# A change to a kernel

A Trainium2 kernel in raw Bass. Each change is traced through the code before it is run; then its result is given, and at the end why.

## The inputs

From the reference program:

~~~python
D_MODEL = 1024
BATCH = 1
SEQ = 512
DEPTH = 1
DEC_BATCH = 8
DEC_SEQ = 1
PAST_LEN = 4096
PAGE_SIZE = 128
A_HEADS = 8
A_HEAD_DIM = 64
A_WIDTH = A_HEADS * A_HEAD_DIM
DECAY_RANK = 64
ICLR_RANK = 64
GATE_RANK = 128
GN_EPS = 64e-5
B_HEADS = 8
B_HEAD_DIM = 64
B_WIDTH = B_HEADS * B_HEAD_DIM
Q_BLOCK = 128
SHIFT_COLS = 3 * A_WIDTH + DECAY_RANK + ICLR_RANK + GATE_RANK
FOX_COLS = 3 * B_WIDTH + B_HEADS
GATE_COLS = 2 * D_MODEL
IN_COLS = SHIFT_COLS + FOX_COLS + GATE_COLS
A_SPLITS = [A_WIDTH, 2 * A_WIDTH, 3 * A_WIDTH, 3 * A_WIDTH + DECAY_RANK, 3 * A_WIDTH + DECAY_RANK + ICLR_RANK]
PEER_HEADS = 8
PEER_N_KEYS = 128
PEER_N_EXPERTS = PEER_N_KEYS * PEER_N_KEYS
PEER_TOPK = 16
PEER_QDIM = 256
PEER_HALF = PEER_QDIM // 2
PEER_BLOCK = 128
DN_ALPHA = (2.0 * DEPTH) ** 0.25
DN_BETA = (8.0 * DEPTH) ** -0.25
LN_EPS = 1e-5
kernel_name = 'rwkv7_fox_peer_hybrid_step'
~~~

The reference program's inputs, by name, type and shape:

~~~text
x_prompt: float32 [1, 512, 1024]
x_sample: float32 [8, 1, 1024]
cache_k: float32 [1, 320, 128, 8, 64]
cache_v: float32 [1, 320, 128, 8, 64]
cache_logf: float32 [1, 320, 128, 8]
state_wkv: float32 [1, 8, 8, 64, 64]
state_shift: float32 [1, 8, 1792]
page_table: int32 [8, 32]
c_prompt: float32 [1, 1024]
c_sample: float32 [8, 1024]
w_ada: float32 [1, 1024, 6144]
b_ada: float32 [1, 6144]
w_in: float32 [1, 1024, 5384]
mu_shift: float32 [1, 1792]
w0: float32 [1, 512]
w2_decay: float32 [1, 64, 512]
a0: float32 [1, 512]
a2_iclr: float32 [1, 64, 512]
g2_gate: float32 [1, 128, 512]
k_k: float32 [1, 512]
k_a: float32 [1, 512]
r_k: float32 [1, 8, 64]
ln_x_w: float32 [1, 512]
ln_x_b: float32 [1, 512]
b_forget: float32 [1, 8]
w_up_a: float32 [1, 512, 1024]
w_up_b: float32 [1, 512, 1024]
w_o: float32 [1, 1024, 1024]
ln1_g: float32 [1, 1024]
ln1_b: float32 [1, 1024]
peer_wq: float32 [1, 1024, 2048]
peer_keys1: float32 [1, 128, 128]
peer_keys2: float32 [1, 128, 128]
peer_u: float32 [1, 16384, 1024]
peer_v: float32 [1, 16384, 1024]
ln2_g: float32 [1, 1024]
ln2_b: float32 [1, 1024]
~~~

## The kernel

This version passes the check below. Parts that the changes do not touch are left out, as marked.

~~~python
from contextlib import ExitStack
import numpy as np
import concourse.bass as bass
from concourse import mybir
P = 128
D = 1024
KD = D // P
T = 512
NT = T // P
NS = 8
TT = T + NS
H = 8
HD = 64
W = H * HD
NC = W // P
SHIFT = 3 * W + 64 + 64 + 128
MS = SHIFT // P
QCOL, KCOL, VCOL, FCOL = SHIFT, SHIFT + W, SHIFT + 2 * W, SHIFT + 3 * W
GCOL = FCOL + H
IN_COLS = GCOL + 2 * D
PAGES = 32
PAGE = 128
POOL = 320
RING = 8
C = 64
NCH = T // C
NG = NCH // 2
LEVELS = 6
PH = 8
KEYS = 128
TOP = 16
SLOTS = PH * TOP
ALPHA = 2.0 ** 0.25
LN_EPS = 1e-5
GN_EPS = 64e-5
DECAY = float(np.exp(-0.5))
SCALE = HD ** -0.5
NEG = -1.0e30
LOW = -3.0e38
CONST = {}
# ... lines 41 to 46 left out
CONST_COLS = _at
CONST_B = CONST["causal"][0]
CONST_C = CONST["headones"][0]
PAR = {}
# ... lines 51 to 55 left out
PAR_ROWS = _at
def constants():
    c = np.zeros((P, CONST_COLS), np.float32)
    p = np.arange(P)
    def put(name, value):
        at, n = CONST[name]
        c[:value.shape[0], at:at + n] = value
# ... lines 63 to 75 left out
    rows = np.zeros((NS + 1, NS + 1, P))
    for n in range(NS + 1):
        rows[n, n] = 1.0
# ... lines 79 to 81 left out
    return c
(LOAD, PROJ, SAMPLE, FOX, PRE, STATE, CHAIN, MIX, OUT, QUERY, PEER) = range(11)
def place_buffers(buffers, limit):
    placed = {}
    for name, n, a, b in sorted(buffers, key=lambda x: -(x[1] + 3200 * (x[3] - x[2]))):
        at, moved = 0, True
        while moved:
            moved = False
            for o, (oat, on, oa, ob) in placed.items():
                if not (b < oa or ob < a) and at < oat + on and oat < at + n:
                    at, moved = oat + on, True
        placed[name] = (at, n, a, b)
        assert at + n <= limit, (name, at + n, limit)
    return placed
BUFFERS = [
    ("const", CONST_B, LOAD, PEER), ("const_b", CONST_C - CONST_B, LOAD, FOX),
    ("const_c", CONST_COLS - CONST_C, PRE, MIX), ("par", PAR_ROWS + 24, LOAD, MIX), ("c_t", KD * 9, LOAD, OUT),
    ("stats", 16, LOAD, PEER), ("eps", 2, LOAD, PEER),
    ("x_rows", NT * D, LOAD, LOAD), ("xs_rows", D, LOAD, LOAD), ("c_rows", 2 * D, LOAD, LOAD),
    ("par_rows", P, LOAD, LOAD), ("shift_rows", SHIFT, LOAD, LOAD), ("shift_t", MS * NS, LOAD, PROJ),
    ("logf_rows", 2 * D, LOAD, LOAD), ("prefix", 2 * D, LOAD, LOAD), ("page_tot", 64, LOAD, LOAD),
    ("ada_t", 16 * 9, LOAD, PROJ), ("ada_rows", 2 * 512, LOAD, LOAD), ("h_t", KD * TT, LOAD, MIX), ("w_f", KD * H, LOAD, PROJ),
    ("wring0", 4096, LOAD, QUERY), ("wring1", 4096, LOAD, QUERY),
    ("mix", MS * TT, PROJ, MIX), ("prev", MS * TT, PROJ, PROJ), ("z9", MS * 9, PROJ, PROJ),
    ("shift_out", 512, PROJ, SAMPLE),
# ... lines 107 to 118 left out
    ("so_rows", W, STATE, MIX), ("vm", 2 * W, CHAIN, CHAIN),
    ("g", 2 * H * P, CHAIN, CHAIN), ("bkn", 2 * NC * P, CHAIN, CHAIN), ("uv", 3 * W, CHAIN, CHAIN),
    ("inv", 2 * NC * C, CHAIN, CHAIN), ("inv_t", 2 * NC * C, CHAIN, CHAIN), ("y", 2 * NC * C, CHAIN, CHAIN),
    ("xt", 2 * NC * C, CHAIN, CHAIN), ("r_sb", NC * C, CHAIN, CHAIN), ("state", NC * C, CHAIN, CHAIN),
    ("o_t", NC * TT, CHAIN, MIX),
    ("n1", NC * TT, MIX, MIX), ("n2", NC * TT, MIX, MIX), ("mixed", KD * TT, MIX, OUT), ("sg", 2 * TT, MIX, MIX),
    ("sgs", KD * NS, MIX, MIX),
    ("x2", NT * D, OUT, OUT), ("xs2", D, OUT, OUT), ("an", 4 * D, OUT, OUT), ("bc", 4 * D, OUT, PEER),
    ("lng", 4 * D, OUT, PEER), ("x1", 5 * D, OUT, PEER), ("h2", 5 * D, OUT, PEER), ("g2s", D, OUT, PEER),
    ("h2_t", KD * TT, OUT, QUERY), ("key_t", 2 * P, OUT, PEER), ("key_rows", 2 * P, OUT, OUT),
    ("qp", 16 * TT, QUERY, PEER), ("ta", 2048, QUERY, PEER), ("tb", 2048, QUERY, PEER),
    ("idx", 5 * SLOTS, QUERY, PEER), ("coef", 5 * SLOTS, QUERY, PEER), ("top", 1552, QUERY, PEER),
    ("rows", RING * D, PEER, PEER), ("diag", RING * P, PEER, PEER), ("stage", 4 * RING, PEER, PEER),
    ("ids_row", NS * PAGES, LOAD, CHAIN), ("ids_col", 2, LOAD, LOAD), ("svalue", 32, STATE, STATE),
    ("so_col", 32, STATE, STATE), ("idx_f", SLOTS, QUERY, PEER), ("idx_s", NS, PEER, PEER),
    ("coef_s", NS * NS, PEER, PEER), ("zero", P, PEER, PEER), ("gelu", 288, PEER, PEER),
]
def psum_jobs():
    jobs = []
    def ring(*names):
        jobs.extend((n, None) for n in names)
    def fixed(bank, name):
        jobs.append((name, bank))
# ... lines 142 to 156 left out
    fixed(7, "lora_s")
    fixed(6, "iclr_s")
    ring(*[f"{x}{c}" for x in ("dec", "iclr", "gate") for c in range(NC)])
    ring(*[f"norm{c}" for c in range(NC)], "norm_s", *[f"bonus{c}" for c in range(NC)], "bonus_s")
    ring(*[f"svec{i}" for i in range(6)], "so")
    for gp in range(NG):
        for n in (2 * gp, 2 * gp + 1):
            ring(f"bk{n}", f"gm{n}_0", f"gm{n}_1")
        for m in (range(0, 3) if gp == 0 else range(2 * gp + 1, 2 * gp + 3)):
            ring(f"vw{m}")
# ... lines 167 to 174 left out
    ring("state", f"vt{NG - 1}")
    ring(*[f"mean{c}" for c in range(NC)], "mean_s", *[f"var{c}" for c in range(NC)], "var_s")
    for br in "AB":
        fixed(6, f"gs{br}")
        fixed(7, f"us{br}")
        ring(*[f"{x}{br}{m}" for m in range(KD) for x in ("g", "u")])
    ring("keys", *[f"{x}{j}" for j in range(8) for x in ("an", "ab")])
    ring(*[f"wo{u}_{t}" for u in range(2) for t in range(NT + 1)])
    ring(*[f"h2{t}_{u}" for t in range(NT) for u in range(2)], "h2s")
    fixed(7, "pqs")
    for m in range(16):
        ring(f"pq{m}")
        if m in (4, 8, 12, 15):
            ring(f"s0_{(m - 1) // 4}")
# ... lines 189 to 197 left out
    for name, bank in jobs:
# ... lines 199 to 203 left out
def hybrid_step(nc, x_prompt, x_sample, cache_k, cache_v, cache_logf, state_wkv, state_shift, page_table,
                c_prompt, c_sample, w_ada, b_ada, w_in, mu_shift, w0, w2_decay, a0, a2_iclr, g2_gate,
                k_k, k_a, r_k, ln_x_w, ln_x_b, b_forget, w_up_a, w_up_b, w_o, ln1_g, ln1_b,
                peer_wq, peer_keys1, peer_keys2, peer_u, peer_v, ln2_g, ln2_b, consts, scratch, scratch_o,
                y_prompt, y_sample, new_k_prompt, new_v_prompt, new_logf_prompt, new_wkv_prompt, new_shift_prompt,
                new_k_sample, new_v_sample, new_logf_sample, new_wkv_sample, new_shift_sample):
    F32 = mybir.dt.float32
    I32 = mybir.dt.int32
    U32 = mybir.dt.uint32
    ALU = mybir.AluOpType
    ACT = mybir.ActivationFunctionType
    AX = mybir.AxisListType
    OFF = bass.IndirectOffsetOnAxis
    ds = bass.ds
    JOB = psum_jobs()
    limit = (nc.sbuf_usable_end - nc.sbuf_base - 64) // 4
    PLACE = place_buffers(BUFFERS, limit)
    ctx = ExitStack()
    with ctx:
        ctx.enter_context(nc.allow_non_contiguous_dma(reason="a page's index a partition"))
        arena = ctx.enter_context(nc.sbuf_tensor("arena", [P, limit], F32))
        bank_of = [ctx.enter_context(nc.psum_tensor(f"bank{i}", [P, 512], F32)) for i in range(8)]
        def sem(name):
            return ctx.enter_context(nc.semaphore(name))
        def buf(name):
            at, n, _, _ = PLACE[name]
            return arena[:, at:at + n]
        def const(name):
            at, n = CONST[name]
            part, base = ("const", 0) if at < CONST_B else ("const_b", CONST_B) if at < CONST_C else ("const_c", CONST_C)
            return buf(part)[:, at - base:at - base + n]
        ident, ones, iota = const("ident"), const("ones"), const("iota")
        rows = const("rows").rearrange("p (n q) -> p n q", n=NS + 1)
        eye = const("eye").rearrange("p (b t) -> p b t", b=NS)
        stats = buf("stats")
        par = buf("par")[:, 0:PAR_ROWS]
        par_more = buf("par")[:, PAR_ROWS:PAR_ROWS + 24]
        one_minus_mu, one_minus_ka = par_more[:, 0:MS], par_more[:, MS:MS + NC]
        def param(name, a=0, b=None):
            at, n = PAR[name]
            return par[:, at + a:at + (n if b is None else b)]
        def blocks(name, n):
            return buf(name).rearrange("p (n x) -> p n x", n=n)
        h_t = blocks("h_t", KD)
        c_t = blocks("c_t", KD)
# ... lines 249 to 258 left out
        def sm(a, b):
            return buf("small")[:, a:b]
# ... lines 261 to 273 left out
        an, bc, lng = buf("an"), blocks("bc", 4), blocks("lng", 4)
# ... lines 275 to 282 left out
        phase_end = sem("phase_end")
# ... lines 284 to 306 left out
        so_in = sem("so_in")
        wkv_stored = sem("wkv_stored")
        an_in = sem("an_in")
        key_in = sem("key_in")
        x2_in = sem("x2_in")
        lng_in = sem("lng_in")
        y_ready = sem("y_ready")
# ... lines 314 to 350 left out
        OUTPUTS = [0]
        TURN = {-1: 0}
# ... lines 353 to 355 left out
        wada = w_ada.rearrange("l (k p) n -> (l p) k n", p=P)
        win = w_in.rearrange("l (k p) n -> (l p) k n", p=P)
        WEIGHTS = [(f"ada{j}", [(wada[:, :, 512 * j:512 * (j + 1)], 0, 512)]) for j in range(4)]
        WEIGHTS += [("q", [(win[:, :, QCOL:QCOL + W], 0, 512)]), ("k", [(win[:, :, KCOL:KCOL + W], 0, 512)]),
                    ("v", [(win[:, :, VCOL:VCOL + W], 0, 512)])]
        WEIGHTS += [(f"z{j}", [(win[:, :, 512 * j:min(512 * (j + 1), SHIFT)], 0, min(512, SHIFT - 512 * j))])
                    for j in range(4)]
        for br, up in (("A", w_up_a), ("B", w_up_b)):
            wup = up.rearrange("l (k p) n -> (l p) k n", p=P)
            g0 = GCOL + (D if br == "B" else 0)
            WEIGHTS += [(f"{br}{j}", [(win[:, :, g0 + 256 * j:g0 + 256 * (j + 1)], 0, 256),
                                      (wup[:, :, 256 * j:256 * (j + 1)], 2048, 256)]) for j in range(4)]
        WEIGHTS += [(f"an{j}", [(wada[:, :, 2 * D + 512 * j:2 * D + 512 * (j + 1)], 0, 512)]) for j in range(8)]
        wov = w_o.rearrange("l (k p) n -> (l p) k n", p=P)
        WEIGHTS += [(f"wo{j}", [(wov[:, :, 512 * j:512 * (j + 1)], 0, 512)]) for j in range(2)]
        wqv = peer_wq.rearrange("l (k p) n -> (l p) k n", p=P)
        WEIGHTS += [(f"wq{j}", [(wqv[:, :, 512 * j:512 * (j + 1)], 0, 512)]) for j in range(4)]
        WJOB = {name: i for i, (name, _) in enumerate(WEIGHTS)}
        def arrivals(i):
            return 16 * sum(len(parts) for j, (_, parts) in enumerate(WEIGHTS[:i + 1]) if j % 2 == i % 2)
        def slot(i, at, k, n):
            return wring[i % 2][:, at:at + k * n].rearrange("p (k n) -> p k n", k=k)
        def full(e, job):
            bank, n = JOB[job]
            e.wait_ge(bank_full[bank], n + 1)
        def read(e, job):
            bank, n = JOB[job]
            e.wait_ge(bank_free[bank], n + 1)
        def bank(job):
            return bank_of[JOB[job][0]]
        def make_link(e, step):
            count = [0]
            def link(ins, job=None, signal=None, at=None):
                if job is not None:
                    ins.then_inc(bank_free[JOB[job][0]], 1)
                    e.wait_ge(bank_free[JOB[job][0]], JOB[job][1] + 1)
                elif signal is not None:
                    ins.then_inc(signal, 1)
                    e.wait_ge(signal, at)
                else:
                    count[0] += 1
                    ins.then_inc(step, 1)
                    e.wait_ge(step, count[0])
            def in_loop(i, turns, per):
                first, k = count[0], [0]
                count[0] += turns * per
                def link_in_loop(ins, wait=True):
                    k[0] += 1
                    assert k[0] <= per
                    ins.then_inc(step, 1)
                    if wait:
                        e.wait_ge(step, i * per + (first + k[0]))
                return link_in_loop
            link.in_loop = in_loop
            return link
        def end_phase(e, phase):
            e.drain().then_inc(phase_end, 1)
            e.wait_ge(phase_end, 3 * (phase + 1))
        def col(name, n, i=0):
            return buf(name)[:, i:i + n]
# ... lines 416 to 422 left out
        def _(sp):
            def load(dst, src, signal):
                sp.dma_start(dst, src).then_inc(signal, 16)
            def store(dst, src):
                sp.dma_start(dst, src).then_inc(stored, 16)
                OUTPUTS[0] += 16
            def weights(*names):
                for name in names:
                    i = WJOB[name]
                    if i >= 2:
                        full(sp, last_use[WEIGHTS[i - 2][0]])
                    for src, at, n in WEIGHTS[i][1]:
                        load(slot(i, at, src.shape[1], n), src, w_in_slot[i % 2])
# ... lines 436 to 451 left out
            load(buf("bf")[0:8, 0:1], b_forget.rearrange("l h -> h l"), forget_in)
            load(buf("bf")[0:8, 8:16], b_forget.to_broadcast([8, H]), forget_in)
            load(buf("w_f").rearrange("p (k n) -> p k n", k=KD), win[:, :, FCOL:FCOL + H], wf_in)
            load(buf("lora")[0:64, 0:512], w2_decay.rearrange("l r n -> (l r) n"), lora_in)
            load(buf("lora")[64:128, 0:512], a2_iclr.rearrange("l r n -> (l r) n"), lora_in)
            load(buf("lora")[:, 512:1024], g2_gate.rearrange("l r n -> (l r) n"), lora_in)
            weights("ada2", "ada3", "q", "k", "v", "z0", "z1", "z2", "z3", "A0", "A1")
            for u in range(4):
                read(sp, f"shift{u}")
                n = min(4, MS - 4 * u) * P
                store(new_shift_sample.rearrange("l b n -> (l b) n")[:, 512 * u:512 * u + n], buf("shift_out")[0:8, 0:n])
                store(new_shift_prompt.rearrange("l b n -> (l b) n")[:, 512 * u:512 * u + n], buf("shift_out")[8:9, 0:n])
                sp.wait_ge(stored, OUTPUTS[0])
                sp.sem_inc(shift_stored, 1)
            nk = new_k_prompt.rearrange("l o (t p) h d -> p (l o t) (h d)", p=P)
            nv = new_v_prompt.rearrange("l o (t p) h d -> p (l o t) (h d)", p=P)
            for t in range(NT):
                read(sp, f"krows{t}")
                store(nk[:, t, :], buf("k_rows"))
                sp.wait_ge(stored, OUTPUTS[0])
                sp.sem_inc(krows_out, 1)
            store(nv, v_rows)
# ... lines 474 to 478 left out
            store(new_logf_sample.rearrange("l b o h -> (l b o) h"), f[0:8, T:TT])
            sp.wait_ge(stored, OUTPUTS[0])
            sp.sem_inc(proj_stored, 1)
            sp.wait_ge(phase_end, 3 * (FOX + 1))
            load(buf("const_c"), consts[:, CONST_C:CONST_COLS], masks_in)
            sp.wait_ge(phase_end, 3 * (PRE + 1))
            load(buf("wkv"), state_wkv.rearrange("l b h (e i) j -> (l b h e) (i j)", e=2), state_in)
            for i in range(6):
                read(sp, f"svec{i}")
            load(scratch.rearrange("k b w -> b k w"), buf("snat")[0:8, :].rearrange("b (k w) -> b k w", k=6), heads_out)
            sp.wait_ge(heads_out, 16)
            heads = scratch.rearrange("k b (h n) -> (b h) k n", h=H)
            for e in range(2):
                load(buf("shead")[e:P:2, :].rearrange("p (k n) -> p k n", k=6), heads, heads_in)
            load(buf("svalue"), scratch[4, :, :].rearrange("b (h e n) -> (b h e) n", h=H, e=2), heads_in)
            sp.wait_ge(wkv_ready, 1)
            store(new_wkv_sample.rearrange("l b h (e i) j -> (l b h e) (i j)", e=2), buf("wkv"))
            sp.wait_ge(wkv_ready, 2)
            load(scratch_o.rearrange("b (h e n) -> (b h e) n", h=H, e=2), buf("so_col"), heads_out)
            sp.wait_ge(heads_out, 32)
            load(buf("so_rows")[0:8, :], scratch_o, so_in)
            sp.wait_ge(stored, OUTPUTS[0])
            sp.sem_inc(wkv_stored, 1)
            read(sp, "state")
            store(new_wkv_prompt.rearrange("l o h i j -> i (l o h) j"),
                  buf("y")[0:64, 0:512].rearrange("i (h j) -> i h j", h=H))
            sp.wait_ge(stored, OUTPUTS[0])
            sp.sem_inc(wkv_stored, 1)
            weights("A2", "A3", "B0", "B1", "B2", "B3", "an0", "an1")
            sp.wait_ge(phase_end, 3 * (MIX + 1))
            load(buf("an")[0:9, :], b_ada[:, 2 * D:6 * D].to_broadcast([9, 4 * D]), an_in)
            load(buf("key_rows")[:, 0:P], peer_keys1.rearrange("l n c -> (l n) c"), key_in)
            load(buf("key_rows")[:, P:2 * P], peer_keys2.rearrange("l n c -> (l n) c"), key_in)
            load(buf("x2").rearrange("p (t d) -> p t d", t=NT), x_prompt.rearrange("o (t p) d -> p (o t) d", p=P), x2_in)
            load(buf("xs2")[0:8, :], x_sample.rearrange("b o d -> b (o d)"), x2_in)
            for i, src in enumerate((ln1_g, ln1_b, ln2_g, ln2_b)):
                load(lng[:, i, :], src.to_broadcast([P, D]), lng_in)
            weights(*[f"an{j}" for j in range(2, 8)], "wo0", "wo1", "wq0", "wq1", "wq2", "wq3")
            for t in range(NT + 1):
                sp.wait_ge(y_ready, t + 1)
                if t < NT:
                    store(y_prompt.rearrange("o (t p) d -> p (o t) d", p=P)[:, t, :], h2[:, t, :])
                else:
                    store(y_sample.rearrange("b o d -> b (o d)"), h2[0:8, NT, :])
            sp.wait_ge(stored, OUTPUTS[0])
        @block.gpsimd
        def _(pool):
            pool.wait_ge(ids_in, 32)
            pages_logf = cache_logf.rearrange("l n s h -> (l n) (s h)")
            for t in range(2):
                nc.gpsimd.indirect_dma_start(buf("logf_rows")[:, t * D:(t + 1) * D], None, pages_logf[:, :],
                                             OFF(ap=buf("ids_col")[:, t:t + 1].bitcast(U32), axis=0)).then_inc(logf_in, 16)
            pool.wait_ge(phase_end, 3 * (LOAD + 1))
            ids = buf("ids_row")[0:1, :].bitcast(I32)
            for past, cache in enumerate((cache_k, cache_v)):
# ... lines 534 to 544 left out
            stage = buf("stage").bitcast(U32)
            pool.wait_ge(phase_end, 3 * (QUERY + 1))
            staged = [0]
            def experts(first, passes):
# ... lines 549 to 571 left out
            for kind in range(2):
                use = TURN[NT] + kind
                for b in range(NS):
                    pool.wait_ge(row_free[b], use + 2)
                    nc.gpsimd.indirect_dma_start(gathered[:, b, :], None, tables[kind][:, :],
                                                 OFF(ap=idx_s[:, b:b + 1], axis=0)).then_inc(row_in[b], 16)
        @block.tensor
        def _(pe):
            mm = nc.tensor.matmul
            def begin(job):
                b, n = JOB[job]
                if n:
                    pe.wait_ge(bank_free[b], n)
                return bank_of[b]
            def end(ins, job):
                ins.then_inc(bank_full[JOB[job][0]], 1)
            def weight(name, k, n, at=0):
                i = WJOB[name]
                pe.wait_ge(w_in_slot[i % 2], arrivals(i))
                return slot(i, at, k, n)
            def product(out, pairs, **more):
                for i, (a, b) in enumerate(pairs):
                    ins = mm(out, a, b, start=i == 0, stop=i == len(pairs) - 1, **more)
                return ins
            def turn(out, in_):
                n = in_.shape[0]
                at = in_.start_partition if isinstance(in_.start_partition, int) else in_.start_partition()
                return nc.tensor.transpose(out, in_, ident[at:at + n, at:at + n])
# ... lines 600 to 606 left out
            def turn_ada(j):
                read(pe, f"ada{j}")
                o = begin(f"adat{j}")
                for m in range(4):
                    ins = turn(o[:, 9 * m:9 * m + 9], buf("ada_rows")[0:9, 512 * (j % 2) + P * m:512 * (j % 2) + P * (m + 1)])
                end(ins, f"adat{j}")
# ... lines 613 to 651 left out
            def rows_s(job, w):
                end(product(begin(job)[0:8, 0:w.shape[2]], [(hs[k], w[:, k, :]) for k in range(KD)]), job)
            def columns(job, w, m):
                end(product(begin(job)[:, :], [(w[:, k, P * m:P * (m + 1)], hp[k]) for k in range(KD)]), job)
# ... lines 656 to 756 left out
            def head_sums(name, src):
                for c in range(NC):
                    end(mm(begin(f"{name}{c}")[:, :], const("headones"), src[:, c, 0:T], start=True, stop=True), f"{name}{c}")
                end(mm(begin(f"{name}_s")[:, 0:NC * NS], const("headones"), src[:, :, T:TT], start=True, stop=True), f"{name}_s")
            pe.wait_ge(squares_ready, 1)
            head_sums("norm", t1)
            pe.wait_ge(rk_product, 1)
            head_sums("bonus", buf("bk")[:, 0:NC * TT].rearrange("p (c t) -> p c t", c=NC))
            end_phase(pe, PRE)
            for i in range(6):
                o = begin(f"svec{i}")
# ... lines 768 to 777 left out
            def channels(gp):
                o = begin(f"vt{gp}")
                for n in (2 * gp, 2 * gp + 1):
                    read(pe, f"vo{n}")
                    for c in range(NC):
                        at = 2 * ((n % 2) * NC + c)
                        ins = mm(o[:, at:at + 2], buf("vm")[0:8, W * (n % 2) + P * c:W * (n % 2) + P * (c + 1)],
                                 ident[0:8, 2 * c:2 * c + 2], start=True, stop=True)
                end(ins, f"vt{gp}")
# ... lines 787 to 824 left out
                def small(job, lhs, rhs):
                    o = begin(job)
                    for q, a in pairs:
                        ins = mm(o[a:a + C, C * q:C * (q + 1)], lhs[a:a + C, q, :], rhs[a:a + C, q, :],
                                 start=True, stop=True)
                    end(ins, job)
# ... lines 831 to 897 left out
            pe.wait_ge(key_in, 32)
            o = begin("keys")
            for i in range(2):
                ins = turn(o[:, P * i:P * (i + 1)], buf("key_rows")[:, P * i:P * (i + 1)])
            end(ins, "keys")
            for j in range(8):
                w = weight(f"an{j}", KD, 512)
                end(product(begin(f"an{j}")[0:9, :], [(c_t[:, k, :], w[:, k, :]) for k in range(KD)]), f"an{j}")
                read(pe, f"an{j}")
                end(mm(begin(f"ab{j}")[:, :], rows[0:9, NS, :], an[0:9, 512 * j:512 * (j + 1)], start=True, stop=True),
                    f"ab{j}")
            for u in range(2):
                w = weight(f"wo{u}", KD, 512)
                for t in range(NT + 1):
                    a, n = (P * t, P) if t < NT else (T, NS)
                    end(product(begin(f"wo{u}_{t}")[0:n, :], [(mixed[:, k, a:a + n], w[:, k, :]) for k in range(KD)]),
                        f"wo{u}_{t}")
            for t in range(NT):
# ... lines 916 to 927 left out
            def key_scores(t, groups=range(4)):
                a, n = (P * t, P) if t < NT else (T, NS)
                for gg in groups:
                    o = begin(f"s{t}_{gg}")
                    for i in range(4):
                        m = 4 * gg + i
                        ins = mm(o[0:n, P * i:P * (i + 1)], qp[:, m, a:a + n], key_t[:, m % 2, :], start=True, stop=True)
                    end(ins, f"s{t}_{gg}")
# ... lines 936 to 986 left out
        def _(act):
            link = make_link(act, scalar_step)
            fn = nc.scalar.activation
            def take(job, out, src, func=ACT.Copy, last=True, **more):
                full(act, job)
                link(fn(out, src, func, **more), job=job if last else None)
# ... lines 993 to 1081 left out
                take(f"iclr{c}", iclr[:, c, 0:T], bank(f"iclr{c}")[:, :], ACT.Sigmoid, bias=param("a0", c, c + 1))
            for c in range(NC):
                take(f"gate{c}", gate[:, c, 0:T], bank(f"gate{c}")[:, :])
            act.wait_ge(norm_ready, 1)
            link(fn(buf("t1"), buf("t1"), ACT.Sqrt), signal=pre_acts, at=1)
            act.wait_ge(logs_ready, 1)
            link(fn(buf("sig"), buf("sig"), ACT.Exp, scale=-DECAY), signal=pre_acts, at=2)
            act.wait_ge(logs_ready, 2)
            link(fn(buf("sig"), buf("iclr"), ACT.Exp, scale=-DECAY))
            link(fn(buf("iclr"), buf("iclr"), ACT.Exp, scale=DECAY), signal=pre_acts, at=3)
            end_phase(act, PRE)
            for i in range(6):
                take(f"svec{i}", buf("snat")[0:8, W * i:W * (i + 1)], bank(f"svec{i}")[0:8, :])
            end_phase(act, STATE)
            take("so", o_t[:, :, T:TT], bank("so")[:, 0:NC * NS].rearrange("p (c b) -> p c b", c=NC))
            def channels(gp):
                o = bank(f"vt{gp}")[:, 0:4 * NC].rearrange("p (b c e) -> p e c b", b=2, e=2)
                for e in range(2):
                    part = slice(C * e, C * (e + 1))
                    take(f"vt{gp}", b_out[part, :, T + 2 * gp:T + 2 * gp + 2], o[part, e, :, :], last=e == 1)
# ... lines 1102 to 1133 left out
            for i, br in enumerate("AB"):
# ... lines 1135 to 1142 left out
                take(f"gs{br}", sgs, bank(f"gs{br}")[:, 0:KD * NS], ACT.Sigmoid)
            end_phase(act, MIX)
            take("keys", buf("key_t"), bank("keys")[:, 0:2 * P])
            for j in range(8):
                take(f"ab{j}", bc[:, j // 2, 512 * (j % 2):512 * (j % 2 + 1)], bank(f"ab{j}")[:, :])
            def root(n, count):
                act.wait_ge(var_ready, count)
                link(fn(stats[0:n, 14:15], stats[0:n, 13:14], ACT.Sqrt, bias=eps[0:n, 0:1]), signal=root_ready, at=count)
# ... lines 1151 to 1158 left out
            def key_scores(t, groups=range(4)):
                n = P if t < NT else NS
                if t >= 2:
                    act.wait_ge(top_done, t - 1)
                for gg in groups:
                    take(f"s{t}_{gg}", buf("ta" if t % 2 == 0 else "tb")[0:n, 512 * gg:512 * (gg + 1)],
                         bank(f"s{t}_{gg}")[0:n, :])
            def gate_exp(t):
                n = P if t < NT else NS
                act.wait_ge(gate_ready, t + 1)
                link(fn(coef[0:n, t, :], coef[0:n, t, :], ACT.Exp), signal=gate_exps, at=t + 1)
            def gelu_exp(t):
                act.wait_ge(gelu_arg, t + 1)
                link(fn(gelu[:, 0:SLOTS], gelu[:, 0:SLOTS], ACT.Tanh, scale=0.7978845608028654), signal=gelu_tanh, at=t + 1)
# ... lines 1173 to 1205 left out
        def _(dve):
# ... lines 1207 to 1209 left out
            MUL, ADD, SUB, MAX, MIN = ALU.mult, ALU.add, ALU.subtract, ALU.max, ALU.min
            def along(x, shape, *axes):
                for a in axes:
                    x = x.unsqueeze(a)
                return x.to_broadcast(shape)
# ... lines 1215 to 1255 left out
                    def page_dot(j):
                        dve.wait_ge(page_loaded[j], b * 64 + gg * 16 + 16)
                        tt(pages[:, j, :], pages[:, j, :], qflat[:, ds(b * W, W)], MUL).then_inc(page_product, 1)
                    def page_sum(j):
                        dve.wait_ge(page_product, b * PAGES + gg * RING + (j + 1))
                        red(scores[:, :, ds(b * PAGES + gg * RING + j, 1)].rearrange("p h o -> p (h o)"),
                            pages[:, j, :].rearrange("p (h d) -> p h d", h=H), AX.X, ADD).then_inc(page_free[j], 1)
# ... lines 1263 to 1312 left out
            NR = NT * H
# ... lines 1314 to 1325 left out
            R, K, V = mix[:, 0:NC, :], mix[:, NC:2 * NC, :], mix[:, 2 * NC:3 * NC, :]
# ... lines 1327 to 1353 left out
            def chunked(x, a=0, b=P):
                return x[a:b, :, 0:T].rearrange("p c (n t) -> p c n t", n=NCH)
# ... lines 1356 to 1376 left out
            S = buf("wkv").rearrange("p (i j) -> p i j", j=HD)
            X = buf("wkv_tmp").rearrange("p (i j) -> p i j", j=HD)
# ... lines 1379 to 1444 left out
                link(ts(n1[:, c, :], n1[:, c, :], param("ln_x_w", c, c + 1), param("ln_x_b", c, c + 1), MUL, ADD))
            link(tt(n1, n1, R, ADD))
            link(tt(o_t, n1, gate, MUL), signal=a_ready, at=1)
            for br in "AB":
                for m in range(KD):
                    read(dve, f"g{br}{m}")
                    full(dve, f"u{br}{m}")
# ... lines 1452 to 1463 left out
                else:
                    link(tt(sgs, sgs, o, MUL))
                    link(tt(mixed[:, :, T:TT], mixed[:, :, T:TT], sgs, ADD), job="usB")
            end_phase(dve, MIX)
            dve.wait_ge(an_in, 16)
            for j in range(8):
                full(dve, f"an{j}")
                part = an[0:9, 512 * j:512 * (j + 1)]
                if j // 2 == 2:
                    link(tt(part, part, bank(f"an{j}")[0:9, :], ADD))
                    link(nc.vector.tensor_scalar_add(part, part, 1.0), job=f"an{j}")
                else:
                    link(tt(part, part, bank(f"an{j}")[0:9, :], ADD), job=f"an{j}")
            link(nc.vector.tensor_copy(buf("g2s")[0:8, :], an[0:8, 3 * D:4 * D]))
            dve.wait_ge(x2_in, 32)
            dve.wait_ge(lng_in, 64)
            norms = [0]
            def layer_norm(x, n, i):
                norms[0] += 1
                for u in range(2):
                    link(nc.vector.bn_stats(stats[0:n, 6 * u:6 * u + 6], x[:, 512 * u:512 * (u + 1)]))
                link(nc.vector.bn_aggr(stats[0:n, 12:14], stats[0:n, 0:12]), signal=var_ready, at=norms[0])
                dve.wait_ge(root_ready, norms[0])
                link(nc.vector.reciprocal(stats[0:n, 15:16], stats[0:n, 14:15]))
                link(ts(x, x, stats[0:n, 12:13], stats[0:n, 15:16], SUB, MUL))
                link(tt(x, x, lng[0:n, i, :], MUL))
                return tt(x, x, lng[0:n, i + 1, :], ADD)
            def mod(i, t, n):
                return bc[:, i, :] if t < NT else an[0:8, i * D:(i + 1) * D]
            read(dve, "ab7")
            for u in range(2):
                for t in range(NT + 1):
                    n = P if t < NT else NS
                    full(dve, f"wo{u}_{t}")
                    part = slice(512 * u, 512 * (u + 1))
                    link(tt(x1[0:n, t, part], bank(f"wo{u}_{t}")[0:n, :], mod(0, t, n)[:, part], MUL), job=f"wo{u}_{t}")
            for t in range(NT + 1):
# ... lines 1501 to 1508 left out
            def field(at, n):
                return top[:, at:at + n]
# ... lines 1511 to 1519 left out
            def top16(link, values, indices, src, spare):
                rows = range(src.shape[1])
                steps = (lambda i: nc.vector.max(values[:, i, 0:8], src[:, i, :]),
                         lambda i: nc.vector.max_index(indices[:, i, 0:8], values[:, i, 0:8], src[:, i, :]),
                         lambda i: nc.vector.match_replace(spare[:, i, :], values[:, i, 0:8], src[:, i, :], LOW),
                         lambda i: nc.vector.max(values[:, i, 8:16], spare[:, i, :]),
                         lambda i: nc.vector.max_index(indices[:, i, 8:16], values[:, i, 8:16], spare[:, i, :]))
                for step in steps:
                    dve.sem_inc(sort_tick, 1)
                    for i in rows:
                        link(step(i), wait=i == rows[-1])
            CHOOSE = 30
            def choose_head(link, t, i, head=0):
# ... lines 1533 to 1552 left out
            def gates(t):
                n = P if t < NT else NS
                gate_t = coef[0:n, t, :].rearrange("p (h k) -> p h k", h=PH)
                link(nc.vector.tensor_copy(smax[0:n], gate_t[:, :, 0]), signal=top_done, at=t + 1)
                link(tt(gate_t, gate_t, along(smax[0:n], [n, PH, TOP], 2), SUB), signal=gate_ready, at=t + 1)
                dve.wait_ge(gate_exps, t + 1)
                link(red(ssum[0:n], gate_t, AX.X, ADD))
                link(nc.vector.reciprocal(ssum[0:n], ssum[0:n]))
                link(tt(gate_t, gate_t, along(ssum[0:n], [n, PH, TOP], 2), MUL),
                     signal=idx_ready if t < NT else top_s_ready, at=t + 1 if t < NT else 1)
# ... lines 1563 to 1572 left out
            def gelu_times_gate(x, y, gate_x, count):
                link(tt(y, x, x, MUL))
                link(ts(y, y, 0.044715, 1.0, MUL, ADD))
                link(tt(y, y, x, MUL), signal=gelu_arg, at=count)
                dve.wait_ge(gelu_tanh, count)
                link(stt(y, y, 1.0, x, ADD, MUL))
                return lambda out: stt(out, y, 0.5, gate_x, MUL, MUL)
            def output(t, n):
                for u in range(2):
                    part = slice(512 * u, 512 * (u + 1))
                    job = f"y{t}_{u}" if t < NT else f"ys_{u}"
                    full(dve, job)
                    g2 = bc[:, 3, part] if t < NT else buf("g2s")[0:8, part]
                    link(tt(h2[0:n, t, part], bank(job)[0:n, :], g2, MUL), job=job)
                link(stt(h2[0:n, t, :], x1[0:n, t, :], ALPHA, h2[0:n, t, :], MUL, ADD))
                link(layer_norm(h2[0:n, t, :], n, 2), signal=y_ready, at=t + 1)
# ... lines 1589 to 1636 left out
INPUTS = ["x_prompt", "x_sample", "cache_k", "cache_v", "cache_logf", "state_wkv", "state_shift", "page_table",
# ... lines 1638 to 1640 left out
OUTPUT_SHAPES = [(1, T, D), (NS, 1, D), (1, 1, T, H, HD), (1, 1, T, H, HD), (1, 1, T, H), (1, 1, H, HD, HD),
                 (1, 1, SHIFT), (1, NS, 1, H, HD), (1, NS, 1, H, HD), (1, NS, 1, H), (1, NS, H, HD, HD), (1, NS, SHIFT)]
def kernel(**inputs):
# ... lines 1644 to 1646 left out
    arrays, args = {}, []
    for name in INPUTS:
        a = np.ascontiguousarray(inputs[name])
        arrays[f"in_{name}"] = a
        args.append(nc.dram_tensor(f"in_{name}", a.shape, mybir.dt.from_np(a.dtype), kind="ExternalInput").ap())
    arrays["in_constants"] = constants()
    args.append(nc.dram_tensor("in_constants", (P, CONST_COLS), mybir.dt.float32, kind="ExternalInput").ap())
    args.append(nc.dram_tensor("scratch_heads", (6, NS, W), mybir.dt.float32, kind="Internal").ap())
    args.append(nc.dram_tensor("scratch_out", (NS, W), mybir.dt.float32, kind="Internal").ap())
    for i, shape in enumerate(OUTPUT_SHAPES):
        args.append(nc.dram_tensor(f"out_{i}", shape, mybir.dt.float32, kind="ExternalOutput").ap())
    hybrid_step(nc, *args)
    r = run_bass_kernel_spmd(nc, [arrays], core_ids=[0])
    return tuple(r.results[0][f"out_{i}"] for i in range(len(OUTPUT_SHAPES)))
~~~

## The check

Each version is built for the chip and then run in the instruction-level simulator with its race detector on. The run must end, and the outputs must be finite and agree with the reference within bounds. A version can fail by a data race, a semaphore race, a deadlock, NaN or inf, wrong values, a read of memory that it has not written, or a refusal by the build. The simulator fills memory that was never written with NaN and refuses most reads of bytes that still belong to an earlier tile.

## Change 1, to the kernel above

~~~diff
--- before.py
+++ after.py
@@ -83,7 +83,7 @@
 (LOAD, PROJ, SAMPLE, FOX, PRE, STATE, CHAIN, MIX, OUT, QUERY, PEER) = range(11)
 def place_buffers(buffers, limit):
     placed = {}
-    for name, n, a, b in sorted(buffers, key=lambda x: -(x[1] + 3200 * (x[3] - x[2]))):
+    for name, n, a, b in sorted(buffers, key=lambda x: -(x[1] + 1200 * (x[3] - x[2]) + 2000 * (x[2] <= PRE <= x[3]))):
         at, moved = 0, True
         while moved:
             moved = False
@@ -95,7 +95,7 @@
     return placed
 BUFFERS = [
     ("const", CONST_B, LOAD, PEER), ("const_b", CONST_C - CONST_B, LOAD, FOX),
-    ("const_c", CONST_COLS - CONST_C, PRE, MIX), ("par", PAR_ROWS + 24, LOAD, MIX), ("c_t", KD * 9, LOAD, OUT),
+    ("const_c", CONST_COLS - CONST_C, PRE, MIX), ("par", PAR_ROWS + 24, LOAD, MIX), ("c_t", KD * 9, LOAD, PRE),
     ("stats", 16, LOAD, PEER), ("eps", 2, LOAD, PEER),
     ("x_rows", NT * D, LOAD, LOAD), ("xs_rows", D, LOAD, LOAD), ("c_rows", 2 * D, LOAD, LOAD),
     ("par_rows", P, LOAD, LOAD), ("shift_rows", SHIFT, LOAD, LOAD), ("shift_t", MS * NS, LOAD, PROJ),
@@ -123,7 +123,8 @@
     ("o_t", NC * TT, CHAIN, MIX),
     ("n1", NC * TT, MIX, MIX), ("n2", NC * TT, MIX, MIX), ("mixed", KD * TT, MIX, OUT), ("sg", 2 * TT, MIX, MIX),
     ("sgs", KD * NS, MIX, MIX),
-    ("x2", NT * D, OUT, OUT), ("xs2", D, OUT, OUT), ("an", 4 * D, OUT, OUT), ("bc", 4 * D, OUT, PEER),
+    ("x2", NT * D, OUT, OUT), ("xs2", D, OUT, OUT), ("an", 4 * D, MIX, OUT), ("bc", 4 * D, MIX, PEER),
+    ("bb", 4 * D, MIX, MIX), ("an_rows", 2 * 512, PRE, PRE),
     ("lng", 4 * D, OUT, PEER), ("x1", 5 * D, OUT, PEER), ("h2", 5 * D, OUT, PEER), ("g2s", D, OUT, PEER),
     ("h2_t", KD * TT, OUT, QUERY), ("key_t", 2 * P, OUT, PEER), ("key_rows", 2 * P, OUT, OUT),
     ("qp", 16 * TT, QUERY, PEER), ("ta", 2048, QUERY, PEER), ("tb", 2048, QUERY, PEER),
@@ -157,7 +158,10 @@
     fixed(7, "lora_s")
     fixed(6, "iclr_s")
     ring(*[f"{x}{c}" for x in ("dec", "iclr", "gate") for c in range(NC)])
-    ring(*[f"norm{c}" for c in range(NC)], "norm_s", *[f"bonus{c}" for c in range(NC)], "bonus_s")
+    ring(*[f"an{j}" for j in range(5)])
+    ring(*[f"norm{c}" for c in range(NC)], "norm_s")
+    ring(*[f"an{j}" for j in range(5, 8)])
+    ring(*[f"bonus{c}" for c in range(NC)], "bonus_s")
     ring(*[f"svec{i}" for i in range(6)], "so")
     for gp in range(NG):
         for n in (2 * gp, 2 * gp + 1):
@@ -178,7 +182,7 @@
         fixed(6, f"gs{br}")
         fixed(7, f"us{br}")
         ring(*[f"{x}{br}{m}" for m in range(KD) for x in ("g", "u")])
-    ring("keys", *[f"{x}{j}" for j in range(8) for x in ("an", "ab")])
+    ring("keys")
     ring(*[f"wo{u}_{t}" for u in range(2) for t in range(NT + 1)])
     ring(*[f"h2{t}_{u}" for t in range(NT) for u in range(2)], "h2s")
     fixed(7, "pqs")
@@ -204,7 +208,7 @@
 def hybrid_step(nc, x_prompt, x_sample, cache_k, cache_v, cache_logf, state_wkv, state_shift, page_table,
                 c_prompt, c_sample, w_ada, b_ada, w_in, mu_shift, w0, w2_decay, a0, a2_iclr, g2_gate,
                 k_k, k_a, r_k, ln_x_w, ln_x_b, b_forget, w_up_a, w_up_b, w_o, ln1_g, ln1_b,
-                peer_wq, peer_keys1, peer_keys2, peer_u, peer_v, ln2_g, ln2_b, consts, scratch, scratch_o,
+                peer_wq, peer_keys1, peer_keys2, peer_u, peer_v, ln2_g, ln2_b, consts, scratch, scratch_o, scratch_m,
                 y_prompt, y_sample, new_k_prompt, new_v_prompt, new_logf_prompt, new_wkv_prompt, new_shift_prompt,
                 new_k_sample, new_v_sample, new_logf_sample, new_wkv_sample, new_shift_sample):
     F32 = mybir.dt.float32
@@ -307,6 +311,7 @@
         so_in = sem("so_in")
         wkv_stored = sem("wkv_stored")
         an_in = sem("an_in")
+        mod_out = [sem("mod_out0"), sem("mod_out1")]
         key_in = sem("key_in")
         x2_in = sem("x2_in")
         lng_in = sem("lng_in")
@@ -360,12 +365,12 @@
                     ("v", [(win[:, :, VCOL:VCOL + W], 0, 512)])]
         WEIGHTS += [(f"z{j}", [(win[:, :, 512 * j:min(512 * (j + 1), SHIFT)], 0, min(512, SHIFT - 512 * j))])
                     for j in range(4)]
+        WEIGHTS += [(f"an{j}", [(wada[:, :, 2 * D + 512 * j:2 * D + 512 * (j + 1)], 0, 512)]) for j in range(8)]
         for br, up in (("A", w_up_a), ("B", w_up_b)):
             wup = up.rearrange("l (k p) n -> (l p) k n", p=P)
             g0 = GCOL + (D if br == "B" else 0)
             WEIGHTS += [(f"{br}{j}", [(win[:, :, g0 + 256 * j:g0 + 256 * (j + 1)], 0, 256),
                                       (wup[:, :, 256 * j:256 * (j + 1)], 2048, 256)]) for j in range(4)]
-        WEIGHTS += [(f"an{j}", [(wada[:, :, 2 * D + 512 * j:2 * D + 512 * (j + 1)], 0, 512)]) for j in range(8)]
         wov = w_o.rearrange("l (k p) n -> (l p) k n", p=P)
         WEIGHTS += [(f"wo{j}", [(wov[:, :, 512 * j:512 * (j + 1)], 0, 512)]) for j in range(2)]
         wqv = peer_wq.rearrange("l (k p) n -> (l p) k n", p=P)
@@ -455,7 +460,7 @@
             load(buf("lora")[0:64, 0:512], w2_decay.rearrange("l r n -> (l r) n"), lora_in)
             load(buf("lora")[64:128, 0:512], a2_iclr.rearrange("l r n -> (l r) n"), lora_in)
             load(buf("lora")[:, 512:1024], g2_gate.rearrange("l r n -> (l r) n"), lora_in)
-            weights("ada2", "ada3", "q", "k", "v", "z0", "z1", "z2", "z3", "A0", "A1")
+            weights("ada2", "ada3", "q", "k", "v", "z0", "z1", "z2", "z3", "an0", "an1")
             for u in range(4):
                 read(sp, f"shift{u}")
                 n = min(4, MS - 4 * u) * P
@@ -481,6 +486,10 @@
             sp.sem_inc(proj_stored, 1)
             sp.wait_ge(phase_end, 3 * (FOX + 1))
             load(buf("const_c"), consts[:, CONST_C:CONST_COLS], masks_in)
+            for j in range(8):
+                read(sp, f"an{j}")
+                load(scratch_m[:, 512 * j:512 * (j + 1)], buf("an_rows")[0:9, 512 * (j % 2):512 * (j % 2 + 1)], mod_out[j % 2])
+                weights(f"an{j + 2}" if j < 6 else f"A{j - 6}")
             sp.wait_ge(phase_end, 3 * (PRE + 1))
             load(buf("wkv"), state_wkv.rearrange("l b h (e i) j -> (l b h e) (i j)", e=2), state_in)
             for i in range(6):
@@ -504,16 +513,21 @@
                   buf("y")[0:64, 0:512].rearrange("i (h j) -> i h j", h=H))
             sp.wait_ge(stored, OUTPUTS[0])
             sp.sem_inc(wkv_stored, 1)
-            weights("A2", "A3", "B0", "B1", "B2", "B3", "an0", "an1")
+            sp.wait_ge(phase_end, 3 * (CHAIN + 1))
+            sp.wait_ge(mod_out[0], 4 * 16)
+            sp.wait_ge(mod_out[1], 4 * 16)
+            load(buf("bb"), b_ada[:, 2 * D:6 * D].to_broadcast([P, 4 * D]), an_in)
+            load(buf("bc"), scratch_m[8:9, :].to_broadcast([P, 4 * D]), an_in)
+            load(buf("an")[0:8, :], scratch_m[0:8, :], an_in)
+            weights("A2", "A3", "B0", "B1", "B2", "B3", "wo0", "wo1")
             sp.wait_ge(phase_end, 3 * (MIX + 1))
-            load(buf("an")[0:9, :], b_ada[:, 2 * D:6 * D].to_broadcast([9, 4 * D]), an_in)
             load(buf("key_rows")[:, 0:P], peer_keys1.rearrange("l n c -> (l n) c"), key_in)
             load(buf("key_rows")[:, P:2 * P], peer_keys2.rearrange("l n c -> (l n) c"), key_in)
             load(buf("x2").rearrange("p (t d) -> p t d", t=NT), x_prompt.rearrange("o (t p) d -> p (o t) d", p=P), x2_in)
             load(buf("xs2")[0:8, :], x_sample.rearrange("b o d -> b (o d)"), x2_in)
             for i, src in enumerate((ln1_g, ln1_b, ln2_g, ln2_b)):
                 load(lng[:, i, :], src.to_broadcast([P, D]), lng_in)
-            weights(*[f"an{j}" for j in range(2, 8)], "wo0", "wo1", "wq0", "wq1", "wq2", "wq3")
+            weights("wq0", "wq1", "wq2", "wq3")
             for t in range(NT + 1):
                 sp.wait_ge(y_ready, t + 1)
                 if t < NT:
@@ -758,8 +772,14 @@
                 for c in range(NC):
                     end(mm(begin(f"{name}{c}")[:, :], const("headones"), src[:, c, 0:T], start=True, stop=True), f"{name}{c}")
                 end(mm(begin(f"{name}_s")[:, 0:NC * NS], const("headones"), src[:, :, T:TT], start=True, stop=True), f"{name}_s")
+            def modulations(js):
+                for j in js:
+                    w = weight(f"an{j}", KD, 512)
+                    end(product(begin(f"an{j}")[0:9, :], [(c_t[:, k, :], w[:, k, :]) for k in range(KD)]), f"an{j}")
+            modulations(range(5))
             pe.wait_ge(squares_ready, 1)
             head_sums("norm", t1)
+            modulations(range(5, 8))
             pe.wait_ge(rk_product, 1)
             head_sums("bonus", buf("bk")[:, 0:NC * TT].rearrange("p (c t) -> p c t", c=NC))
             end_phase(pe, PRE)
@@ -900,12 +920,6 @@
             for i in range(2):
                 ins = turn(o[:, P * i:P * (i + 1)], buf("key_rows")[:, P * i:P * (i + 1)])
             end(ins, "keys")
-            for j in range(8):
-                w = weight(f"an{j}", KD, 512)
-                end(product(begin(f"an{j}")[0:9, :], [(c_t[:, k, :], w[:, k, :]) for k in range(KD)]), f"an{j}")
-                read(pe, f"an{j}")
-                end(mm(begin(f"ab{j}")[:, :], rows[0:9, NS, :], an[0:9, 512 * j:512 * (j + 1)], start=True, stop=True),
-                    f"ab{j}")
             for u in range(2):
                 w = weight(f"wo{u}", KD, 512)
                 for t in range(NT + 1):
@@ -1082,13 +1096,22 @@
                 take(f"iclr{c}", iclr[:, c, 0:T], bank(f"iclr{c}")[:, :], ACT.Sigmoid, bias=param("a0", c, c + 1))
             for c in range(NC):
                 take(f"gate{c}", gate[:, c, 0:T], bank(f"gate{c}")[:, :])
+            def modulations(js):
+                for j in js:
+                    if j >= 2:
+                        act.wait_ge(mod_out[j % 2], 16 * (j // 2))
+                    take(f"an{j}", buf("an_rows")[0:9, 512 * (j % 2):512 * (j % 2 + 1)], bank(f"an{j}")[0:9, :])
+            modulations(range(5))
             act.wait_ge(norm_ready, 1)
             link(fn(buf("t1"), buf("t1"), ACT.Sqrt), signal=pre_acts, at=1)
+            modulations(range(5, 8))
             act.wait_ge(logs_ready, 1)
             link(fn(buf("sig"), buf("sig"), ACT.Exp, scale=-DECAY), signal=pre_acts, at=2)
             act.wait_ge(logs_ready, 2)
             link(fn(buf("sig"), buf("iclr"), ACT.Exp, scale=-DECAY))
             link(fn(buf("iclr"), buf("iclr"), ACT.Exp, scale=DECAY), signal=pre_acts, at=3)
+            act.wait_ge(mod_out[0], 4 * 16)
+            act.wait_ge(mod_out[1], 4 * 16)
             end_phase(act, PRE)
             for i in range(6):
                 take(f"svec{i}", buf("snat")[0:8, W * i:W * (i + 1)], bank(f"svec{i}")[0:8, :])
@@ -1143,8 +1166,6 @@
                 take(f"gs{br}", sgs, bank(f"gs{br}")[:, 0:KD * NS], ACT.Sigmoid)
             end_phase(act, MIX)
             take("keys", buf("key_t"), bank("keys")[:, 0:2 * P])
-            for j in range(8):
-                take(f"ab{j}", bc[:, j // 2, 512 * (j % 2):512 * (j % 2 + 1)], bank(f"ab{j}")[:, :])
             def root(n, count):
                 act.wait_ge(var_ready, count)
                 link(fn(stats[0:n, 14:15], stats[0:n, 13:14], ACT.Sqrt, bias=eps[0:n, 0:1]), signal=root_ready, at=count)
@@ -1445,6 +1466,11 @@
                 link(ts(n1[:, c, :], n1[:, c, :], param("ln_x_w", c, c + 1), param("ln_x_b", c, c + 1), MUL, ADD))
             link(tt(n1, n1, R, ADD))
             link(tt(o_t, n1, gate, MUL), signal=a_ready, at=1)
+            dve.wait_ge(an_in, 48)
+            for x, n in ((an, NS), (buf("bc"), P)):
+                for i in range(4):
+                    part = slice(i * D, (i + 1) * D)
+                    link(stt(x[0:n, part], x[0:n, part], 1.0 if i == 2 else 0.0, buf("bb")[0:n, part], ADD, ADD))
             for br in "AB":
                 for m in range(KD):
                     read(dve, f"g{br}{m}")
@@ -1465,15 +1491,6 @@
                     link(tt(sgs, sgs, o, MUL))
                     link(tt(mixed[:, :, T:TT], mixed[:, :, T:TT], sgs, ADD), job="usB")
             end_phase(dve, MIX)
-            dve.wait_ge(an_in, 16)
-            for j in range(8):
-                full(dve, f"an{j}")
-                part = an[0:9, 512 * j:512 * (j + 1)]
-                if j // 2 == 2:
-                    link(tt(part, part, bank(f"an{j}")[0:9, :], ADD))
-                    link(nc.vector.tensor_scalar_add(part, part, 1.0), job=f"an{j}")
-                else:
-                    link(tt(part, part, bank(f"an{j}")[0:9, :], ADD), job=f"an{j}")
             link(nc.vector.tensor_copy(buf("g2s")[0:8, :], an[0:8, 3 * D:4 * D]))
             dve.wait_ge(x2_in, 32)
             dve.wait_ge(lng_in, 64)
@@ -1490,7 +1507,6 @@
                 return tt(x, x, lng[0:n, i + 1, :], ADD)
             def mod(i, t, n):
                 return bc[:, i, :] if t < NT else an[0:8, i * D:(i + 1) * D]
-            read(dve, "ab7")
             for u in range(2):
                 for t in range(NT + 1):
                     n = P if t < NT else NS
@@ -1653,6 +1669,7 @@
     args.append(nc.dram_tensor("in_constants", (P, CONST_COLS), mybir.dt.float32, kind="ExternalInput").ap())
     args.append(nc.dram_tensor("scratch_heads", (6, NS, W), mybir.dt.float32, kind="Internal").ap())
     args.append(nc.dram_tensor("scratch_out", (NS, W), mybir.dt.float32, kind="Internal").ap())
+    args.append(nc.dram_tensor("scratch_modulations", (NS + 1, 4 * D), mybir.dt.float32, kind="Internal").ap())
     for i, shape in enumerate(OUTPUT_SHAPES):
         args.append(nc.dram_tensor(f"out_{i}", shape, mybir.dt.float32, kind="ExternalOutput").ap())
     hybrid_step(nc, *args)
~~~

### Trace

1. The hunks in order.
- `place_buffers`: new sort key; arena offsets move.
- `c_t` lifetime ends at PRE instead of OUT.
- `an`, `bc` begin at MIX; new `bb` (4096 words, MIX) and `an_rows` (1024 words, PRE).
- `psum_jobs`: `an0..4`, `an5..7` join the PRE ring; `ab*` removed.
- Signature gains `scratch_m`; semaphores `mod_out0/1`.
- `WEIGHTS`: `an*` move before `A*`; indices become ada 0-3, q/k/v 4-6, z 7-10, an 11-18, A 19-22, B 23-26, wo 27-28, wq 29-32.
- sp: `an0`, `an1` prefetched; loop storing `an_rows` to `scratch_m`; loads of `bb`, `bc`, `an` after CHAIN; `wo0/1` moved earlier; last `weights` shortened.
- pe: `modulations` added in PRE; OUT products removed.
- act: `modulations` and two `mod_out` waits in PRE; `ab` takes removed.
- dve: bias add in MIX; the `an` loop and `read(dve, "ab7")` removed.
- DRAM tensor `scratch_modulations` [9, 4096].

2. Space. MIX gains `an`, `bc`, `bb`: 3 × 4096 words = 48 KiB per partition. Among the printed MIX residents, `h_t` 4160, two rings 8192, `mix` 14 × 520 = 7280, `o_t`, `n1`, `n2` 6240, `mixed` 4160, `sg` 1040, `so_rows` 512 make 31584 words, plus 12288 = 43872 words, about 171 KiB. Constants and lines 107 to 118 are left out, so the total against `limit` cannot be formed. The `assert at + n <= limit` remains an unquantified risk.

3. Weight ring. Does a load overwrite a slot still in use? Slot is `i % 2`: `an0` (11) slot 1, `an1` (12) slot 0. `weights` runs `full(sp, last_use[WEIGHTS[i - 2][0]])`: `an0` waits for z2's last use, as A0 did at index 11 before. Trip j=0 loads `an2` (13) after job `an0` is full; j=5 loads `an7` (18) after `an5`; j=6 loads `A0` (19) after `an6` (17); j=7 loads `A1` after `an7`. `arrivals` is computed from the list, so it follows the reorder: for `an0`, odd indices 1 to 11, six single-part loads, 96. One weight per slot semaphore is in flight, because the next is issued only after pe consumed the previous. The `last_use` table is not printed; the job names `an{j}` are unchanged.

4. `wo0`, `wo1` (27, 28) now wait for the last use of B2, B3 inside MIX, and both rings live to QUERY. `wq0` waits for wo0's last use in OUT, after the `x2` and `lng` loads are already issued. Nothing in MIX depends on sp past that point, so no cycle forms.

5. `an_rows`, first write. Act writes it after its `end_phase` of FOX, within the PRE lifetime. j=0: `take` waits `full(act, "an0")`, copies PSUM rows 0:9 to columns 0:512, increments `bank_free`. An ACT Copy from PSUM to SBUF in fp32 is legal. sp's `read(sp, "an0")` waits on that increment, then stores with `mod_out[0]` += 16.

6. `an_rows`, reuse. Can act overwrite a half while its store still reads it? j=2 waits `mod_out[0] >= 16`, j=3 `mod_out[1] >= 16`, j=4 `mod_out[0] >= 32`, j=6 `>= 48`, j=7 `mod_out[1] >= 48`. The Trainium skill, "DMA: Bandwidth & Descriptors", warns that two DMAs in flight on one semaphore can fill each other's count. Store j+2 is issued only after `read(sp, f"an{j+2}")`, which follows act's take, which follows act's wait for store j. One DMA per semaphore is in flight, so each value has a single meaning. Final counts: 4 × 16 = 64 on each.

7. End of life of `an_rows`. STATE buffers may share its bytes. Act waits both semaphores to 64 before `end_phase(act, PRE)`, and the phase end needs act's increment (`3 * (phase + 1)`). The stores have completed before any STATE write.

8. Deadlock in PRE? pe order: lora jobs, an0-4, `squares_ready`, norm, an5-7, `rk_product`, bonus; this matches the ring order. an0-4 need banks freed by earlier ring jobs (dec, iclr, gate, taken by act before its `modulations`), and weights that sp issues after act's take of job j-2. Chain: pe an0 → act take → sp store, load an2 → pe an2. sp reaches the loop after `phase_end >= 3 * (FOX + 1)` with only the `const_c` load before it. No step needs dve.

9. Second group. Act takes an5 only after `norm_ready` and the Sqrt. pe issues all norm jobs before an5, and they reuse banks of earlier jobs (an0-4 or older), which act frees before `act.wait_ge(norm_ready, 1)`. an5's weight is issued at trip j=3, an6's at j=4, an7's at j=5 after act's take of an5; pe's an7 blocks on that, with norm already issued. an5-7 reuse banks of the norm jobs or older. The readers of the norm banks are left out; `norm_ready` precedes `logs_ready` on act's side. `pre_acts` at=1 is raised before act's an5, so dve proceeds to `rk_product`. A cycle would need `logs_ready` work to block a bank that an5-7 need, and those banks belong to jobs at or before `norm_s`. No printed line closes such a cycle.

10. `c_t`. Its printed OUT reader was the removed product; the new reader is in PRE, before `end_phase(pe, PRE)`, which drains. The shortened lifetime covers it.

11. `scratch_m`. Eight stores cover columns 0:4096, rows 0:9. sp waits both `mod_out` to 64 before reading rows 8:9 and 0:8, so DRAM read follows write by semaphore. The destinations begin at MIX, and sp first waits `phase_end >= 3 * (CHAIN + 1)`. CHAIN buffer `y` was stored earlier, closed by `sp.wait_ge(stored, OUTPUTS[0])`; `so_rows` lives through MIX and cannot overlap. Does CHAIN's end need anything sp issues later? sp raises `wkv_stored` before the wait, and A0, A1 were loaded in PRE. A broadcast source is allowed.

12. dve bias add. `an_in` gets three loads, 48, and `dve.wait_ge(an_in, 48)` is its full total. `stt` computes `(x + s) + bb`, with s = 1.0 for i=2, columns 2048:3072, which equals the old `j // 2 == 2`. Row 8 is the prompt row that `rows[0:9, NS, :]` selected before. Both inputs start at partition 0. Each op is linked; the neighbours `tt(o_t, ...)` and the `g` loop touch other buffers. `buf("bc")` flat column i·D matches `bc[:, i, :]`.

13. Removed waits. `read(dve, "ab7")` ordered act's writes of `bc`; dve now writes `bc` itself before `end_phase(dve, MIX)`. `g2s` copies `an[0:8, 3D:4D]`, rows that are loaded. Row 8 of `an` is never written, and its printed readers, the `ab` matmul and dve's old `an` loop, are gone. `wo` jobs still wait through `begin` and `weight`.

14. Weighing. No printed line yields a certain fault. The riskiest new access is act's rewrite of `an_rows` against the pending store, closed by `act.wait_ge(mod_out[j % 2], 16 * (j // 2))`. The remaining risks are the placement assert, then an unseen bank order in PRE. The forecast is a pass.

Verdict before the run: it passes the check (chance of passing: 77 in 100).

### Result

The version passed the check.

## Why change 1 passed

A near version failed with a semaphore race:

~~~text
SemaphoreRace: Activation (I-7378) waits for semaphore $179 mod_out >= 16, which can be met by SP (I-147) (incremented it to 16) and also by SP (I-151) (incremented it to 32): on hardware the wait may pass after either.
~~~

From that version to this one:

~~~diff
--- before.py
+++ after.py
@@ -312,5 +312,5 @@
         wkv_stored = sem("wkv_stored")
         an_in = sem("an_in")
-        mod_out = sem("mod_out")
+        mod_out = [sem("mod_out0"), sem("mod_out1")]
         key_in = sem("key_in")
         x2_in = sem("x2_in")
@@ -489,5 +489,5 @@
             for j in range(8):
                 read(sp, f"an{j}")
-                load(scratch_m[:, 512 * j:512 * (j + 1)], buf("an_rows")[0:9, 512 * (j % 2):512 * (j % 2 + 1)], mod_out)
+                load(scratch_m[:, 512 * j:512 * (j + 1)], buf("an_rows")[0:9, 512 * (j % 2):512 * (j % 2 + 1)], mod_out[j % 2])
                 weights(f"an{j + 2}" if j < 6 else f"A{j - 6}")
             sp.wait_ge(phase_end, 3 * (PRE + 1))
@@ -515,5 +515,6 @@
             sp.sem_inc(wkv_stored, 1)
             sp.wait_ge(phase_end, 3 * (CHAIN + 1))
-            sp.wait_ge(mod_out, 8 * 16)
+            sp.wait_ge(mod_out[0], 4 * 16)
+            sp.wait_ge(mod_out[1], 4 * 16)
             load(buf("bb"), b_ada[:, 2 * D:6 * D].to_broadcast([P, 4 * D]), an_in)
             load(buf("bc"), scratch_m[8:9, :].to_broadcast([P, 4 * D]), an_in)
@@ -1099,5 +1100,5 @@
                 for j in js:
                     if j >= 2:
-                        act.wait_ge(mod_out, 16 * (j - 1))
+                        act.wait_ge(mod_out[j % 2], 16 * (j // 2))
                     take(f"an{j}", buf("an_rows")[0:9, 512 * (j % 2):512 * (j % 2 + 1)], bank(f"an{j}")[0:9, :])
             modulations(range(5))
@@ -1110,5 +1111,6 @@
             link(fn(buf("sig"), buf("iclr"), ACT.Exp, scale=-DECAY))
             link(fn(buf("iclr"), buf("iclr"), ACT.Exp, scale=DECAY), signal=pre_acts, at=3)
-            act.wait_ge(mod_out, 8 * 16)
+            act.wait_ge(mod_out[0], 4 * 16)
+            act.wait_ge(mod_out[1], 4 * 16)
             end_phase(act, PRE)
             for i in range(6):
~~~

The weakest place is the reuse of the two halves of `an_rows`. Act rewrites half `j % 2` while sp's store of trip j-2 may still be reading it, and `act.wait_ge(mod_out[j % 2], 16 * (j // 2))` closes that. The deciding rule comes from the Trainium skill, "DMA: Bandwidth & Descriptors": with two DMAs in flight on one semaphore, the later one's engine completions can fill the count before the earlier has landed, so each in-flight slot needs its own semaphore. Here store j+2 is issued only after `read(sp, f"an{j}")` passes for j+2, which follows act's `take`, which follows act's wait for store j. Each semaphore carries one DMA at a time, and 16, 32, 48 each have one source.

The near version used one `mod_out` and `act.wait_ge(mod_out, 16 * (j - 1))`. At j=2 that is `mod_out >= 16`, the wait in the message. Trips 0 and 1 have no such wait, so both stores can be in flight; I-147 and I-151 are likely those two. The second store's increments could release act onto columns 0:512 while the first store still reads them. Message and skill agree. A chip run of either version: not run.

The trace in hindsight. Step 6 decided it: one store in flight per semaphore; its values 16, 16, 32, 48, 48 and totals of 64 recount correctly. Steps 2, 3, 8 and 9 rested on left-out lines: buffer sizes, the `last_use` table, the bank assignment in `psum_jobs`, and the readers of the norm banks. Step 11 left dve's part in ending CHAIN unseen. The pass settles that the placement assert holds and that the PRE bank order ran to the end in the simulator; it settles nothing about the chip.

To carry over. When a change drains a two-half staging buffer by DMA and the writer waits on a DMA semaphore before reusing a half, check that any DMA on that semaphore which the wait does not count is ordered after the wait or after the DMAs that it counts, as one semaphore for each half gives here.
